# A change to a kernel

A Trainium2 kernel in raw Bass. Each change is traced through the code before it is run; then its result is given, and at the end why.

## The inputs

From the reference program:

~~~python
D_MODEL = 2048
BATCH = 1
SEQ = 256
DEPTH = 1
N_BRANCH = 4
BRANCH_WIDTH = D_MODEL // 4
LRU_WIDTH = BRANCH_WIDTH
LRU_BLOCKS = 8
LRU_BLOCK_DIM = LRU_WIDTH // LRU_BLOCKS
LRU_CONV = 4
LRU_C = 8.0
POOL_WIDTH = BRANCH_WIDTH
POOL_WINDOWS = (2, 4, 8, 16)
POOL_GROUPS = 4
POOL_GROUP_DIM = POOL_WIDTH // POOL_GROUPS
SCONV_WIDTH = BRANCH_WIDTH
SCONV_K = 3
ATTN_HEADS = 8
HEAD_DIM = BRANCH_WIDTH // ATTN_HEADS
ATTN_WIDTH = ATTN_HEADS * HEAD_DIM
Q_BLOCK = 128
D_FF = 4 * D_MODEL
EPS = 1e-6
IN_SIZES = (LRU_WIDTH, POOL_WIDTH, 3 * SCONV_WIDTH, 3 * ATTN_WIDTH, ATTN_HEADS, N_BRANCH * D_MODEL)
N_IN = sum(IN_SIZES)
HEAD_DIM_2 = 64
A_HEADS = 8
A_WIDTH = A_HEADS * HEAD_DIM_2
DILATED_PAIRS = ((128, 1), (512, 4), (2048, 16))
B_WIDTH = 512
CONV_WIDTH = 31
C_Q_HEADS = 16
C_KV_HEADS = 2
C_WIDTH = C_Q_HEADS * HEAD_DIM_2
C_WINDOW = 128
MIX_WIDTH = A_WIDTH + B_WIDTH + C_WIDTH
IN_WIDTH = sum(IN_WIDTHS)
D_FF_2 = -(-(8 * D_MODEL) // (3 * 256)) * 256
BLOCK = 128
def setup_inputs(seed=0):
    out = dict(first_inputs(seed))
    for name, value in second_inputs(seed + 1).items():
        if name != "x":
            out[name + "_2"] = value
    return out
def setup_inputs(seed=0):
    import zlib
    import numpy as np
    out = dict(_drawn_inputs(seed))
    spreads = {}
    factors = {'lru_br': 8.0,
     'lru_bi': 8.0,
     'q_norm_g': 4.522,
     'k_norm_g': 4.631,
     'norm1_g_2': 8.0,
     'a_q_g_2': 8.0,
     'a_k_g_2': 8.0,
     'conv_b_2': 26.001,
     'conv_ln_g_2': 45.395,
     'conv_ln_b_2': 43.936,
     'c_q_g_2': 8.0,
     'c_k_g_2': 8.0,
     'c_sinks_2': 129.716,
     'norm2_g_2': 6.291}
    for name, (base, spread) in spreads.items():
        noise = np.random.default_rng([zlib.crc32(name.encode()), seed]).standard_normal(out[name].shape)
        drawn = base * np.exp(spread * noise) if base else spread * noise
        out[name] = __import__('jax').numpy.asarray(drawn.astype(out[name].dtype))
    for name, factor in factors.items():
        out[name] = (out[name] * factor).astype(out[name].dtype)
    return out
~~~

## The kernel

This version passes the check below. Parts that the changes do not touch are left out, as marked.

~~~python
from contextlib import ExitStack
import numpy as np
import concourse.bass as bass
from concourse import mybir
F32 = mybir.dt.float32
F32R = mybir.dt.float32r
I32 = mybir.dt.int32
ALU = mybir.AluOpType
ACT = mybir.ActivationFunctionType
AX = mybir.AxisListType
P = 128
T = 256
MT = T // P
D = 2048
KT = D // P
NW = 512
UK = 4
UN = KT // UK
RAW = 4
SPL = 2
HV = 2
W = 512
CT = W // P
NB = 4
HEADS = 8
HD = 64
# ... lines 27 to 41 left out
NPAR = 46
B_QG, B_KG, B_AQG, B_AKG, B_CQG, B_CKG, B_FB, B_SINK = 0, 64, 128, 192, 256, 320, 384, 392
NBC = 408
READERS = (
# ... lines 46 to 52 stand in the diff
    + ("AD" * 4 + "DDDD") * 2
)
GROUPS = [(0, (0, 2, 4, 6)), (0, (1, 3, 5, 7)), (1, (0, 2)), (1, (4, 6)), (1, (1, 3)), (1, (5, 7))]
K_DIL, K_CONV, K_WIN0, K_WIN1 = 0, 4, 8, 12
CH2_LOOP = 4
CH2_FIRST = FF2 // NW - 2 * CH2_LOOP
def readers_before(run, who):
    return READERS[:run].count(who)
def blocks_of(group):
    tile, heads = group
    return [(h, kt) for h in heads for kt in range(tile + 1)]
def build(nc, t, out):
    ctx = ExitStack()
    with ctx:
        sem = lambda name: ctx.enter_context(nc.semaphore(name))
        base = -(-nc.sbuf_base // 32) * 32
        room = (nc.sbuf_usable_end - base) // KB - 1
        ctx.enter_context(nc.sbuf_tensor("arena", [P, room * 256], F32))
        def at(name, kb, shape, dtype=F32):
            return nc.alloc_sbuf_tensor_at(name, shape, dtype, offset=base + int(kb * KB))
        raw = at("raw", 0, [P, RAW, UK, NW])
        whi = at("whi", 32, [P, SPL, UK, NW], F32R)
        wlo = at("wlo", 48, [P, SPL, UK, NW], F32R)
        opA_hi = at("opA_hi", 64, [P, KT, T], F32R)
# ... lines 77 to 86 stand in the diff
        tri = at("tri", c0 + 0.5, [P, P])
        ones = at("ones", c0 + 1, [P, P])
        mask = at("mask", c0 + 1.5, [P, T])
        par = at("par", c0 + 2.5, [P, CT, NPAR])
        bcast = at("bcast", c0 + 3.25, [P, NBC])
        f_raw = at("f_raw", c0 + 5, [P, KT, HEADS])
        steps = at("steps", c0 + 8, [P, 16], I32)
        f_hi = at("f_hi", c0 + 5.5, [P, KT, HEADS], F32R)
        f_lo = at("f_lo", c0 + 6, [P, KT, HEADS], F32R)
# ... lines 96 to 98 left out
        used = [0]
        def small(n):
            used[0] += n
            assert used[0] <= 384
# ... lines 103 to 108 stand in the diff
        recip_count = small(16 * CT).rearrange("p (g t) -> p g t", g=CT)
        negmax, rowsum, rinv = small(16), small(16), small(16)
        hsum, hroot, hinv = small(16), small(16), small(16)
        rows_par = at("rows_par", 156, [P, W])
# ... lines 113 to 139 left out
        acc = ctx.enter_context(nc.psum_tensor("acc", [P, 2, MT, NW], F32))
        tp = ctx.enter_context(nc.psum_tensor("tp", [P, 2, NW], F32))
        sd = ctx.enter_context(nc.psum_tensor("sd", [P, 2, NW], F32))
# ... lines 143 to 181 left out
        lo_split = sem("lo_split")
        units_used = sem("units_used")
        read_act = sem("read_act")
        read_dve = sem("read_dve")
        turned = sem("turned")
        op_hi = sem("op_hi")
        op_lo = sem("op_lo")
        staged = sem("staged")
# ... lines 190 to 195 stand in the diff
        dve_own, pool_own = sem("dve_own"), sem("pool_own")
        consts, pads = sem("consts"), sem("pads")
        rc_ready = sem("rc_ready")
# ... lines 199 to 212 left out
        f_split, f_mm, f_tok, f_abs, f_exp, f_log, f_cum, cum_mm = [
            sem("f_" + n) for n in ("split", "mm", "tok", "abs", "exp", "log", "cum", "cumm")]
# ... lines 215 to 232 left out
        class Chain:
# ... lines 234 to 239 left out
            def need(self, n):
                self.eng.wait_ge(self.s, n)
            def done(self, ins):
                self.need(self.mark(ins))
# ... lines 244 to 253 left out
        def load_unit(eng, group, j, w, kt, col, cols=NW):
            if not (isinstance(group, int) and group == 0):
                eng.wait_ge(lo_split, group * (UN * HV) + (j - RAW + 1) * HV)
            src = w[:, kt:kt + UK, col:col + cols] if isinstance(col, int) else w[:, kt:kt + UK, bass.ds(col, cols)]
            eng.dma_start(raw[:, j, :, 0:cols], src).then_inc(landed[j], 16)
        halves = [slice(h * (UK // HV), (h + 1) * (UK // HV)) for h in range(HV)]
        def hi_unit(eng, group, j, cols=NW):
            eng.wait_ge(landed[j], group * 16 + 16)
            if not (isinstance(group, int) and group == 0 and j < SPL):
                eng.wait_ge(units_used, group * UN + j - SPL + 1)
            for half in range(HV):
                k = halves[half]
                eng.activation(whi[:, j % SPL, k, 0:cols], raw[:, j, k, 0:cols], ACT.Copy).then_inc(hi_split, 1)
        def lo_unit(eng, group, j, cols=NW):
            for half in range(HV):
                k = halves[half]
                eng.wait_ge(hi_split, group * (UN * HV) + j * HV + half + 1)
                eng.tensor_tensor(wlo[:, j % SPL, k, 0:cols], raw[:, j, k, 0:cols],
                                  whi[:, j % SPL, k, 0:cols].bitcast(F32), ALU.subtract).then_inc(lo_split, 1)
        def unit_products(eng, group, j, pair, hi, lo, kt, first, last, cols=NW, mid=None):
            s = j % SPL
            for i in range(UK):
                if mid and i == UK // HV:
                    mid()
                if i % (UK // HV) == 0:
                    eng.wait_ge(lo_split, group * (UN * HV) + j * HV + i // (UK // HV) + 1)
                for m in range(MT):
                    o = acc[:, pair, m, 0:cols]
                    a_hi = hi[:, kt + i, m * P:(m + 1) * P]
                    a_lo = lo[:, kt + i, m * P:(m + 1) * P]
                    eng.matmul(o, a_hi, whi[:, s, i, 0:cols], start=first and i == 0, stop=False)
# ... lines 285 to 290 stand in the diff
            who = READERS[run - 2]
            count = readers_before(run - 1, who)
            step = runs_a if who == "A" else runs_d
            eng.wait_ge(read_act if who == "A" else read_dve, count * MT + (i * (step * MT) if step else 0))
        def turn(eng, src, before):
            for m in range(MT):
                if not (isinstance(before, int) and before == 0):
                    eng.wait_ge(op_lo, before + m - 1)
                for c in range(CT):
                    tr = eng.transpose(tp[:, m, c * P:(c + 1) * P], src(m, c), ident[:, :])
# ... lines 301 to 307 stand in the diff
            for m in range(MT):
                eng.wait_ge(op_hi, before + m + 1)
                eng.tensor_tensor(lo[:, kt:kt + CT, m * P:(m + 1) * P],
                                  tp[:, m].rearrange("p (c t) -> p c t", c=CT),
                                  hi[:, kt:kt + CT, m * P:(m + 1) * P].bitcast(F32),
                                  ALU.subtract).then_inc(op_lo, 1)
# ... lines 314 to 319 stand in the diff
        LOOP2_RUNS, LOOP2_UNITS = 12, 12 * UN
        OUT2 = ([(k, n + m, k == K_CONV, k == K_WIN0) for n in (0, 2) for k in (K_CONV, K_WIN0) for m in range(2)]
                + [(k, n, True, True) for k in (K_WIN1, K_DIL) for n in range(UN)])
# ... lines 323 to 375 left out
        MIX_KT = {1: K_WIN0, 2: K_WIN1, 3: K_DIL}
# ... lines 377 to 382 left out
        def chunk(n, width=NW):
            return slice(n * width, (n + 1) * width) if isinstance(n, int) else bass.ds(n * width, width)
# ... lines 385 to 387 left out
        def _(sp):
# ... lines 389 to 470 left out
            for n in range(UN):
                for m in range(MT):
                    sp.wait_ge(read_dve, (READERS.count("D") - UN + n) * MT + m + 1)
                    sp.dma_start(out[0, m * P:(m + 1) * P, chunk(n)], xres[:, m, chunk(n)]).then_inc(stored, 16)
            sp.wait_ge(stored, UN * MT * 16)
        @block.gpsimd
        def _(pool):
# ... lines 478 to 502 left out
            for g in range(CT):
# ... lines 504 to 511 left out
                pool.tensor_tensor(xpT[:, g, PP:], dst[:, PP:], xpT[:, g, PP:], ALU.subtract).then_inc(pooled, 1)
# ... lines 513 to 515 left out
            pool.tensor_scalar(lru_om[:, :, :], lru_om[:, :, :], -1.0, 1.0, ALU.mult, ALU.add).then_inc(asq_ready, 1)
            pool.wait_ge(g_ready, CT)
            pool.tensor_tensor(lru_g[:, :, :], lru_g[:, :, :], lru_u[:, :, :], ALU.mult).then_inc(gu_ready, 1)
            def head_squares(before):
                pool.wait_ge(read_act, readers_before(HEAD1.index(IN_Q) + before + 1, "A") * MT)
                pool.tensor_tensor(lru_om[:, :, :].rearrange("p c t -> p (c t)"),
                                   stage[:, :, :].rearrange("p m n -> p (m n)"),
                                   stage[:, :, :].rearrange("p m n -> p (m n)"), ALU.mult).then_inc(head_sq, 1)
# ... lines 524 to 530 left out
            def merge(n):
                for k in range(1, NB):
                    run = R_GATE0 + n * 2 * NB + NB + k
                    pool.wait_ge(read_dve, readers_before(run + 1, "D") * MT)
                    if k > 1:
                        pool.wait_ge(merged_ready, n * (NB - 1) + k - 1)
                    pool.tensor_tensor(xres[:, :, chunk(n)], xres[:, :, chunk(n)], stage[:, :, :],
                                       ALU.add).then_inc(merged_ready, 1)
            for n in range(UN):
                merge(n)
            def gained(run, n, gain=gainB):
                pool.wait_ge(read_dve, readers_before(run + 1, "D") * MT)
# ... lines 543 to 560 stand in the diff
            pool.memset(hT[:, :, 0:CP], 0.0).then_inc(pads2, 1)
            n0 = own.mark(pool.memset(win_mask[:, :], 0.0))
            pool.iota(dist[:, 0, :], pattern=[[-1, P]], base=NW, channel_multiplier=1).then_inc(masks_raw, 1)
            pool.iota(dist[:, 1, :], pattern=[[-1, P]], base=NW, channel_multiplier=1).then_inc(masks_raw, 1)
# ... lines 565 to 578 left out
            pool.tensor_tensor(dil_mask[:, 0:P], near[:, :], far[:, :], ALU.add).then_inc(masks_ready, 1)
            def head2_squares(n):
                run, src, _, _, width = NORMS2[n]
                pool.wait_ge(read_act, readers_before(R_HEAD2 + run + 1, "A") * MT)
# ... lines 583 to 593 left out
            pool.wait_ge(read_act, readers_before(R_HEAD2 + 2, "A") * MT)
            pool.tensor_tensor(stage[:, :, :], u_sb[:, :, :], sig_sb[:, :, :], ALU.mult).then_inc(glu_ready, 1)
# ... lines 596 to 598 left out
            for c in (2, 3):
                pool.tensor_scalar(yT[:, c, :], hT[:, c, 0:T], par[:, c, R_CONV2:R_CONV2 + 1],
                                   par[:, c, R_CONV2B:R_CONV2B + 1], ALU.mult, ALU.add).then_inc(tap_first, 1)
            def add_taps(k0, k1):
                for k in range(k0, k1):
                    for c in (2, 3):
# ... lines 605 to 610 left out
                        pool.tensor_tensor(yT[:, c, :], yT[:, c, :], product, ALU.add).then_inc(tap_added, 1)
# ... lines 612 to 623 left out
            head2_gain(3)
            head2_squares(4)
            head2_gain(4)
# ... lines 627 to 633 stand in the diff
            def evac(run, out, func=ACT.Copy, done=None, cols=NW):
# ... lines 635 to 642 stand in the diff
                act.activation(out, tp[0:rows, n % 2].rearrange("p (c t) -> p c t", c=CT), ACT.Copy).then_inc(side_read, 1)
            def channel_copy(n, dst, pad):
                for m in range(MT):
                    side_copy(n + m, dst[:, :, pad + m * P:pad + (m + 1) * P])
            def norm_squares(norm, n):
# ... lines 648 to 650 left out
                for m in range(MT):
                    act.activation(junk[:, m, :], xres[:, m, chunk(n)], ACT.Square,
# ... lines 653 to 669 left out
            def copy_probsT(a, g):
# ... lines 671 to 673 left out
                act.activation(a.probsT[:, :], sd[:, 1, :], ACT.Copy).then_inc(pT_ready, 1)
# ... lines 675 to 693 left out
            def side(s):
                if s == 3:
                    act.wait_ge(f_in, 16)
                    act.activation(f_hi[:, :, :], f_raw[:, :, :], ACT.Copy).then_inc(f_split, 1)
                if s == 4:
                    act.wait_ge(rstd_done, 1)
                    evac(0, lambda m: stage[:, m, :])
                    act.wait_ge(par_turned, 1)
                    act.activation(par[:, :, :], sd[:, 0, 0:CT * NPAR].rearrange("p (c r) -> p c r", c=CT),
                                   ACT.Copy).then_inc(par_ready, 1)
                if s == 5:
                    act.wait_ge(f_mm, 1)
                    act.activation(f_heads[0:HEADS, :], sd[0:HEADS, 1, 0:T], ACT.Copy).then_inc(f_rows, 1)
                if s == 6:
                    act.wait_ge(f_mm, 2)
                    for m in range(MT):
                        act.activation(ftok[:, m * HEADS:(m + 1) * HEADS], sd[:, 1, T + m * HEADS:T + (m + 1) * HEADS],
                                       ACT.Copy, scale=rstd[:, m:m + 1]).then_inc(f_tok, 1)
# ... lines 712 to 746 left out
                if s == 25:
                    act.wait_ge(h_ready, CT)
                    act.activation(opB_hi[:, 0:CT, :], lru_u[:, :, :], ACT.Copy).then_inc(y_hi, 1)
# ... lines 750 to 760 left out
                if s == 31:
                    act.wait_ge(sc_gated, 1)
                    act.activation(opB_hi[:, 2 * CT:3 * CT, :], lru_z[:, :, :], ACT.Copy).then_inc(y_hi, 1)
# ... lines 764 to 789 left out
            def merged_hi(c):
                turned_hi(act, T_MERGED + c * MT, opA_hi, c * CT)
                act.dma_start(xres[:, :, chunk(c)],
                              t["x"][0].rearrange("(m p) d -> p m d", p=P)[:, :, chunk(c)]).then_inc(x_back[c], 16)
# ... lines 794 to 807 left out
            for n in range(UN):
                for j in range(UN):
# ... lines 810 to 812 left out
                    if n and j == 0:
                        act.wait_ge(read_dve, readers_before(R_OUT + n, "D") * MT)
                        norm_squares(1, n - 1)
                    if n and j == 2:
                        turned_hi(act, T_XN2 + (n - 1) * MT, opB_hi, (n - 1) * CT)
            for c in range(UN):
                for j in range(UN):
                    hi_unit(act, G_UP0 + c, j)
                    if j == 0 and c == 0:
# ... lines 822 to 838 stand in the diff
                    for j in range(UN):
# ... lines 840 to 856 stand in the diff
                    if n and j == 2:
                        turned_hi(act, T_XN3 + (n - 1) * MT, opB_hi, (n - 1) * CT)
            def evac2(r, out, func=ACT.Copy):
                evac(R_HEAD2 + r, out, func, (G_HEAD2 + r + 1) * UN, head2_cols(HEAD2[r]))
            def tp_copy(name, out, func=ACT.Copy):
                b, n = tp_use(name)
                act.wait_ge(tp_full[b], n + 1)
                act.activation(out, tp[:, b].rearrange("p (c t) -> p c t", c=CT), func).then_inc(tp_free[b], 1)
            def mix_turned_hi(name, a, m):
                b, n = tp_use(name)
                act.wait_ge(tp_full[b], n + 1)
                kt = MIX_KT[a]
                act.activation(opA_hi[:, kt:kt + CT, m * P:(m + 1) * P], tp[:, b].rearrange("p (c t) -> p c t", c=CT),
                               ACT.Copy).then_inc(mix_hi, 1)
# ... lines 871 to 873 left out
            def side2(s):
                if s == 0:
                    act.wait_ge(read_dve, readers_before(R_HEAD2, "D") * MT)
# ... lines 877 to 903 left out
                if s == 31:
                    act.activation(opA_hi[:, K_CONV:K_CONV + CT, :], silT[:, :, :], ACT.Copy).then_inc(conf_hi, 1)
# ... lines 906 to 931 left out
                if s % UN == 0 and 0 < s <= 8 * UN:
                    r = s // UN - 1
                    if r == 0:
                        act.wait_ge(rstd_done, 3)
# ... lines 936 to 969 left out
            for i in range(2):
                for r in range(LOOP2_RUNS):
                    for j in range(UN):
# ... lines 973 to 976 left out
                        if r % 2 == 0 and 1 <= c <= CH2_LOOP and j == 2:
                            before = T_HID2 + (CH2_FIRST + c - 1) * MT
                            turned_hi(act, i * (CH2_LOOP * MT) + before, opA_hi, (c - 1) * CT)
        @block.tensor
        def _(pe):
            def products(group, run, j, hi, lo, kt, mid=None):
                if j == 0:
                    pair_free(pe, run)
                unit_products(pe, group, j, run % 2, hi, lo, kt, j == 0, j == UN - 1, mid=mid)
            def stage_operand(c, before, staged_by):
                pe.wait_ge(staged, staged_by)
                turn(pe, lambda m, b: stage[:, m, b * P:(b + 1) * P], before)
# ... lines 989 to 1003 left out
            def lru_products(w):
                for c in range(CT):
                    mm = pe.matmul(sd[:, c // 2, (c % 2) * T:(c % 2 + 1) * T], w[:, c, :], lru_u[:, c, :],
                                   start=True, stop=True)
                mm.then_inc(lru_mm, 1)
            def qk(a, g):
# ... lines 1010 to 1013 left out
                for i, h in enumerate(heads):
                    mm = pe.matmul(sd[:, 0, i * width:(i + 1) * width], a.q(h)[:, tile * P:(tile + 1) * P],
# ... lines 1016 to 1024 left out
            def pv(a, g):
                tile = GROUPS[g][0]
                pe.wait_ge(pT_ready, a.first + g + 1)
                for b, (h, kt) in enumerate(blocks_of(GROUPS[g])):
                    mm = pe.matmul(a.out(tile)[:, h * HD:(h + 1) * HD], a.probsT[:, b * P:(b + 1) * P],
# ... lines 1030 to 1042 left out
            def side(s):
# ... lines 1044 to 1049 left out
                if s == 3:
                    pe.wait_ge(f_split, 2)
                    for kt in range(KT):
# ... lines 1053 to 1055 left out
                        mm = pe.matmul(o, f_hi[:, kt, :], opA_lo[:, kt, :], start=False, stop=kt == KT - 1)
# ... lines 1057 to 1082 left out
                if s == 16:
                    pe.wait_ge(read_dve, 2)
                    stage_turn(4)
                if s == 20:
                    pe.wait_ge(read_act, 8)
                    stage_turn(6)
                if s == 24:
                    pe.wait_ge(pooled, CT)
                    pe.wait_ge(g_ready, CT)
                    for c in range(CT):
                        mm = pe.matmul(sd[:, c // 2, (c % 2) * T:(c % 2 + 1) * T], pw_sb[:, c, :],
                                       xpT[:, c, PP:], start=True, stop=True)
                    mm.then_inc(pool_mm, 1)
# ... lines 1096 to 1111 left out
            def xn_ready(j, before=T_XN):
                pe.wait_ge(op_lo, before + (j + 1) * MT)
# ... lines 1114 to 1124 left out
            for k in range(NB):
                if k == 0:
                    pe.wait_ge(y_lo, 6)
                if k == NB - 1:
                    pe.wait_ge(op_lo, T_MERGED)
# ... lines 1130 to 1147 left out
            gate_turn(2, last=True)
            for n in range(UN):
                for j in range(UN):
                    if n == 0:
                        xn_ready(j, T_MERGED)
                    products(G_OUT + n, R_OUT + n, j, opA_hi, opA_lo, UK * j)
                    if n == 0 and j == 0:
                        merged_turn(3)
                    if n and j == 0:
                        stage_operand(n - 1, T_XN2 + (n - 1) * MT, n * MT)
            for c in range(UN):
# ... lines 1159 to 1194 stand in the diff
                    pe.wait_ge(tp_free[b], n)
                for c, x in enumerate(blocks):
                    tr = pe.transpose(tp[:, b, c * P:(c + 1) * P], x, ident[:, :])
# ... lines 1198 to 1212 left out
            def pv_wait(a):
                def wait(g):
                    tile = GROUPS[g][0]
                    pe.wait_ge(tp_free[0], tp_use(f"o{a.set}{tile}")[1])
                    if a.set == 3:
                        pe.wait_ge(read_act, readers_before(R_HEAD2 + len(HEAD2), "A") * MT)
# ... lines 1219 to 1225 stand in the diff
                        tp_turn(f"h{m}", quarters(stage[:, m, :]))
                if s in TURNS2:
                    qk_turn(*TURNS2[s])
# ... lines 1229 to 1238 left out
                    tp_turn(f"n{s - 28}", quarters(y_tok[:, s - 28, :]))
                if s in MIX2:
                    mix_turn(*MIX2[s])
# ... lines 1242 to 1248 stand in the diff
                if s == LAST_MIX:
                    mix_turn("mix31", 3, 1)
                for a in attentions[1:]:
                    attention_mid(a, s)
            for r, col in enumerate(HEAD2):
                for j in range(UN):
                    if r == 0:
                        xn_ready(j, T_XN3)
                    if j == 0:
                        pair_free(pe, R_HEAD2 + r)
                    unit_products(pe, G_HEAD2 + r, j, r % 2, opB_hi, opB_lo, UK * j, j == 0, j == UN - 1, head2_cols(col),
                                  lambda: mid2(r * UN + j))
                    side2(r * UN + j)
            for u, (kt, n, first, last) in enumerate(OUT2):
                run = R_OUT2 + (u - UN if u >= 2 * UN else n)
# ... lines 1264 to 1272 left out
            def hidden_turn(before, run, i=0):
                pe.wait_ge(read_dve, i * (2 * CH2_LOOP * MT) + readers_before(run + 1, "D") * MT)
# ... lines 1275 to 1295 left out
            for i in range(2):
                for r in range(LOOP2_RUNS):
                    pairs = r < 2 * CH2_LOOP
                    c = r // 2
                    before = T_HID2 + CH2_FIRST * MT
                    for j in range(UN):
                        if j == 0:
                            pair_free(pe, R_LOOP2 + r, i, CH2_LOOP, 2 * CH2_LOOP)
                        if r == 2 * CH2_LOOP:
                            pe.wait_ge(op_lo, i * (CH2_LOOP * MT) + before + (j + 1) * MT)
# ... lines 1306 to 1310 left out
        def _(dve):
            own = Chain(dve, dve_own)
            def first_gained(j):
                dve.wait_ge(x_in[j], 32)
                dve.tensor_tensor(x_gained[:, :, chunk(j)], xres[:, :, chunk(j)],
                                  gainB[:, chunk(j)].unsqueeze(1).to_broadcast([P, MT, NW]), ALU.mult).then_inc(xg_done, 1)
            def mean_square(norm):
                dve.wait_ge(sq_done, (norm + 1) * UN * MT)
                own.done(dve.tensor_reduce(msq[:, :], sumsq[:, :, :], AX.X, ALU.add))
                dve.tensor_scalar(msq[:, :], msq[:, :], 1.0 / D, EPS, ALU.mult, ALU.add).then_inc(msq_done, 1)
            def inverse_rms(norm):
                dve.wait_ge(rms_done, norm + 1)
                dve.reciprocal(rstd[:, :], rms[:, :]).then_inc(rstd_done, 1)
# ... lines 1324 to 1384 left out
            def normalise(a, tile):
                cols = slice(tile * HEADS, (tile + 1) * HEADS)
# ... lines 1387 to 1397 left out
            def attention_side(a, s):
                s = s - A0[a.set]
                if a.sinks and s in (4, 8):
                    tile = int(s == 8)
                    cols = slice(tile * HEADS, (tile + 1) * HEADS)
# ... lines 1403 to 1408 left out
            def side(s):
# ... lines 1410 to 1471 left out
                if s == 23:
# ... lines 1473 to 1475 left out
                    for c in range(CT):
                        dve.tensor_tensor_scan(lru_u[:, c, :], lru_r[:, c, :], lru_p[:, c, :], 0.0, ALU.mult,
                                               ALU.add).then_inc(h_ready, 1)
# ... lines 1479 to 1485 left out
                if s == 26:
                    taps(lru_z, zT, R_SC, 2, 3, SC_TAPS, sc_ready)
                    dve.wait_ge(y_hi, 1)
                    dve.tensor_tensor(opB_lo[:, 0:CT, :], lru_u[:, :, :], opB_hi[:, 0:CT, :].bitcast(F32),
                                      ALU.subtract).then_inc(y_lo, 1)
                if s == 27:
                    head_scale(0, q_aug, B_QG)
                if s == 28:
                    dve.wait_ge(y_hi, 1 + CT)
                    for c in range(CT):
                        dve.scalar_tensor_tensor(opB_lo[:, CT + c, :], sd[:, c // 2, (c % 2) * T:(c % 2 + 1) * T],
                                                 par[:, c, R_PSCALE:R_PSCALE + 1],
                                                 opB_hi[:, CT + c, :].bitcast(F32), ALU.mult, ALU.subtract).then_inc(y_lo, 1)
# ... lines 1499 to 1502 left out
                if s == 32:
                    dve.wait_ge(y_hi, 2 + CT)
                    dve.tensor_tensor(opB_lo[:, 2 * CT:3 * CT, :], lru_z[:, :, :], opB_hi[:, 2 * CT:3 * CT, :].bitcast(F32),
                                      ALU.subtract).then_inc(y_lo, 1)
# ... lines 1507 to 1509 left out
            def branch_part(n, k, run, done, i=0):
                dve.wait_ge(units_used, done)
                gates_before = (readers_before(R_GATE0, "A") + k + 1) * MT
                dve.wait_ge(read_act, i * (NB * MT) + gates_before)
                if k:
                    before = k - 1 if k > 1 else 0
                    if k > 1 or not isinstance(i, int) or i:
                        dve.wait_ge(merged_ready, i * (NB - 1) + before)
                for m in range(MT):
                    dve.tensor_tensor(stage[:, m, :] if k else xres[:, m, chunk(n)], acc[:, run % 2, m, :],
                                      gates[:, k, m, :], ALU.mult).then_inc(read_dve, 1)
# ... lines 1521 to 1543 left out
            def merged_lo(c):
                turned_lo(dve, T_MERGED + c * MT, opA_hi, opA_lo, c * CT)
            def gate_turn(i, last=False):
                for k in range(NB + 1):
                    for j in range(UN):
                        lo_unit(dve, G_LOOP + k + i * 5, j)
                        if last and k == NB and j >= 2:
                            merged_lo(j - 2)
                        if k == 0 and j == 0:
                            branch_part(i, NB - 1, R_LOOP - 1, i * (5 * UN) + G_LOOP * UN, i)
                        if k == NB and j:
                            branch_part(i + 1, j - 1, R_LOOP + NB + j - 1, i * (5 * UN) + (G_LOOP + NB) * UN + j, i + 1)
# ... lines 1556 to 1561 stand in the diff
                    dve.tensor_tensor(xres[:, m, chunk(n)], acc[:, run % 2, m, :], xres[:, m, chunk(n)],
                                      ALU.add).then_inc(read_dve, 1)
            for n in range(UN):
                for j in range(UN):
# ... lines 1566 to 1570 left out
                    if n and j == 0:
                        dve.wait_ge(x_back[n - 1], 16)
                        add_to_x(R_OUT + n - 1, n - 1, (G_OUT + n) * UN)
                    if n and j == 2:
                        turned_lo(dve, T_XN2 + (n - 1) * MT, opB_hi, opB_lo, (n - 1) * CT)
            for c in range(UN):
                for j in range(UN):
                    lo_unit(dve, G_UP0 + c, j)
                    if j == 0 and c == 0:
                        dve.wait_ge(x_back[3], 16)
# ... lines 1581 to 1607 stand in the diff
            def conv_taps(k0, k1):
                for k in range(k0, k1):
                    for c in (0, 1):
                        w, x = par[:, c, R_CONV2 + k:R_CONV2 + k + 1], hT[:, c, k:k + T]
                        if k == 0:
                            ins = dve.tensor_scalar(yT[:, c, :], x, w, par[:, c, R_CONV2B:R_CONV2B + 1], ALU.mult, ALU.add)
                        else:
                            own.need(conv_marks[c])
                            ins = dve.scalar_tensor_tensor(yT[:, c, :], x, w, yT[:, c, :], ALU.mult, ALU.add)
# ... lines 1617 to 1625 left out
            def mix_turned_lo(name, a, m):
                b, n = tp_use(name)
                kt, tokens = MIX_KT[a], slice(m * P, (m + 1) * P)
                dve.wait_ge(mix_hi, [x for x in TP1 if x.startswith("mix")].index(name) + 1)
                dve.tensor_tensor(opA_lo[:, kt:kt + CT, tokens], tp[:, b].rearrange("p (c t) -> p c t", c=CT),
                                  opA_hi[:, kt:kt + CT, tokens].bitcast(F32), ALU.subtract).then_inc(tp_free[b], 1)
            def side2(s):
# ... lines 1633 to 1639 stand in the diff
                    turned_lo(dve, T_XN3 + 3 * MT, opB_hi, opB_lo, 3 * CT)
                if s == 4:
                    dve.wait_ge(masks_raw, 2)
                    own.mark(dve.tensor_scalar(dist[:, 0, :], dist[:, 0, :], 3, None, ALU.bitwise_and))
# ... lines 1644 to 1647 left out
                    own.done(dve.tensor_scalar(far[:, :], mult4[:, :], -NEG, NEG, ALU.mult, ALU.add))
                    dve.scalar_tensor_tensor(near[:, :], mult16[:, :], float(np.log(1.5)), near[:, :],
                                             ALU.mult, ALU.add).then_inc(mults_ready, 1)
                    dve.scalar_tensor_tensor(far[:, :], mult16[:, :], float(np.log(2)), far[:, :],
                                             ALU.mult, ALU.add).then_inc(mults_ready, 1)
# ... lines 1653 to 1663 left out
                if s in (13, 17, 21, 25, 29):
# ... lines 1665 to 1669 left out
                    dve.tensor_scalar(hsum[:, :], hsum[:, :], 1.0 / HD, EPS, ALU.mult, ALU.add).then_inc(h2_sum, 1)
# ... lines 1671 to 1677 left out
                if s == 26:
# ... lines 1679 to 1684 left out
                    dve.tensor_scalar(bn_var[:, :].unsqueeze(2), bn2[:, :, 1:2], EPS, None, ALU.add).then_inc(ln_var, 1)
                if s == 28:
                    dve.wait_ge(ln_root, 1)
                    own.done(dve.reciprocal(bn_inv[:, :], bn_root[:, :]))
                    for m in range(MT):
                        dve.tensor_scalar(y_tok[:, m, :], y_tok[:, m, :], bn2[:, m, 0:1], bn_inv[:, m:m + 1],
                                          ALU.subtract, ALU.mult).then_inc(ln_done, 1)
                if s == 31:
                    dve.wait_ge(conf_hi, 1)
                    dve.tensor_tensor(opA_lo[:, K_CONV:K_CONV + CT, :], silT[:, :, :],
                                      opA_hi[:, K_CONV:K_CONV + CT, :].bitcast(F32), ALU.subtract).then_inc(conf_lo, 1)
# ... lines 1696 to 1717 left out
            def hidden(run, done, i=0):
                dve.wait_ge(units_used, done)
                dve.wait_ge(read_act, i * (CH2_LOOP * MT) + readers_before(run, "A") * MT)
                for m in range(MT):
                    dve.scalar_tensor_tensor(stage[:, m, :], acc[:, run % 2, m, :], rstd[:, m:m + 1], silu_gate[:, m, :],
                                             ALU.mult, ALU.mult).then_inc(read_dve, 1)
# ... lines 1724 to 1742 left out
            for i in range(2):
                for r in range(LOOP2_RUNS):
                    c = r // 2
                    for j in range(UN):
# ... lines 1747 to 1755 left out
                        if j == 2 and r % 2 == 0 and 1 <= c <= CH2_LOOP:
                            before = T_HID2 + (CH2_FIRST + c - 1) * MT
# ... lines 1758 to 1772 left out
~~~

## The check

Each version is built for the chip and then run in the instruction-level simulator with its race detector on. The run must end, and the outputs must be finite and agree with the reference within bounds. A version can fail by a data race, a semaphore race, a deadlock, NaN or inf, wrong values, a read of memory that it has not written, or a refusal by the build. The simulator fills memory that was never written with NaN and refuses most reads of bytes that still belong to an earlier tile.

## Change 1, to the kernel above

~~~diff
--- before.py
+++ after.py
@@ -46,7 +46,7 @@
     "AAADAAAA"
     + ("AAAA" + "DDDD") * 4
     + "DDDD"
-    + "AAAA" + ("DDDD" + "AAAA") * 3 + "DDDD"
+    + "DDDD" * 8
     + "AAAAAAAA"
     + "DDDD" * 3
     + "AD" * 3 + "DDDD"
@@ -77,10 +77,13 @@
         opA_lo = at("opA_lo", 80, [P, KT, T], F32R)
         opB_hi = at("opB_hi", 96, [P, KT, T], F32R)
         opB_lo = at("opB_lo", 112, [P, KT, T], F32R)
+        opB_both = at("opB_both", 96, [P, 2, KT, T], F32R)
         xres = at("xres", 128, [P, MT, D])
         stage = at("stage", 144, [P, MT, NW])
         gainB = at("gainB", 148, [P, D])
         gates = at("gates", 156, [P, NB, MT, NW])
+        hidT = at("hidT", 144, [P, CT, T])
+        hid_low = at("hid_low", 156, [P, CT, T])
         x_gained = at("x_gained", 96, [P, MT, D])
         c0 = 172
         ident = at("ident", c0, [P, P])
@@ -103,6 +106,7 @@
             return smalls[:, used[0] - n:used[0]]
         sumsq = small(8).rearrange("p (m c) -> p m c", m=MT)
         msq, rms, rstd = small(2), small(2), small(2)
+        rstd_sq = small(2)
         ftok = small(16)
         sp_neg, sp_abs, sp_e, sp_t, sp_r, sp_s, sp_s2, sp_p, logf = [small(16) for _ in range(9)]
         l_neg, l_abs, l_e, l_t, l_r, l_s, l_s2, l_p, l_c, l_c2 = [small(4) for _ in range(10)]
@@ -190,6 +194,7 @@
         x_in = [sem(f"x_in{j}") for j in range(UN)]
         x_back = [sem(f"x_back{j}") for j in range(UN)]
         gain_in = [sem(f"gain_in{n}") for n in range(1, 4)]
+        hidden_low, hidden_ready = sem("hidden_low"), sem("hidden_ready")
         sq_done = sem("sq_done")
         xg_done = sem("xg_done")
         msq_done, rms_done, rstd_done = sem("msq_done"), sem("rms_done"), sem("rstd_done")
@@ -285,6 +290,25 @@
                     eng.matmul(o, a_hi, wlo[:, s, i, 0:cols], start=False, stop=False)
                     mm = eng.matmul(o, a_lo, whi[:, s, i, 0:cols], start=False, stop=last and i == UK - 1)
             mm.then_inc(units_used, 1)
+        def up_bank(group, c):
+            if c < MT:
+                return acc[:, group % 2, c, :]
+            return (sd, tp)[group % 2][:, c - MT, :]
+        def up_products(eng, group, j):
+            s = j % SPL
+            for i in range(UK):
+                if i % (UK // HV) == 0:
+                    eng.wait_ge(lo_split, group * (UN * HV) + j * HV + i // (UK // HV) + 1)
+                kt, last = UK * j + i, j == UN - 1 and i == UK - 1
+                for c in range(CT):
+                    o, cols = up_bank(group, c), slice(c * P, (c + 1) * P)
+                    if last:
+                        eng.matmul(o[:, 0:T], wlo[:, s, i, cols], opB_hi[:, kt, :], start=False, stop=False)
+                    mm = eng.matmul(o.rearrange("p (v t) -> p v t", v=2), whi[:, s, i, cols], opB_both[:, :, kt, :],
+                                    start=j == 0 and i == 0, stop=last)
+                    if not last:
+                        mm = eng.matmul(o[:, 0:T], wlo[:, s, i, cols], opB_hi[:, kt, :], start=False, stop=False)
+            mm.then_inc(units_used, 1)
         def pair_free(eng, run, i=0, runs_a=0, runs_d=0):
             if run < 2:
                 return
@@ -301,7 +325,7 @@
                 tr.then_inc(turned, 1)
         def turned_hi(eng, before, hi, kt):
             for m in range(MT):
-                eng.wait_ge(turned, before + m + 1)
+                eng.wait_ge(turned, turns(before) + m + 1)
                 eng.activation(hi[:, kt:kt + CT, m * P:(m + 1) * P],
                                tp[:, m].rearrange("p (c t) -> p c t", c=CT), ACT.Copy).then_inc(op_hi, 1)
         def turned_lo(eng, before, hi, lo, kt):
@@ -314,6 +338,8 @@
         G_GATE0, G_LOOP, G_OUT, G_UP0, G_DLOOP, G_DLAST = 8, 13, 28, 32, 36, 60
         R_GATE0, R_LOOP, R_OUT, R_UP0, R_DLOOP, R_DLAST = 8, 16, 40, 44, 48, 72
         T_XN, T_YD, T_MERGED, T_XN2, T_HID, T_XN3 = 0, 8, 10, 18, 26, 58
+        def turns(before):
+            return before if before <= T_HID else before - (T_XN3 - T_HID)
         G_HEAD2, G_OUT2, G_PAIR0, G_LOOP2 = 64, 72, 76, 85
         R_HEAD2, R_OUT2, R_PAIR0, R_DOWN0, R_LOOP2 = 76, 84, 96, 102, 106
         T_XN4, T_HID2 = 66, 74
@@ -543,18 +569,9 @@
                 for m in range(MT):
                     pool.tensor_tensor(stage[:, m, :], xres[:, m, chunk(n)], gain[:, chunk(n)],
                                        ALU.mult).then_inc(staged, 1)
-            def squares(run, i=0):
-                for m in range(MT):
-                    pool.wait_ge(read_act, i * (UN * MT) + readers_before(run, "A") * MT + m + 1)
-                    pool.tensor_tensor(stage[:, m, :], stage[:, m, :], stage[:, m, :], ALU.mult).then_inc(staged, 1)
             pool.wait_ge(gain_in[0], 16)
             for n in range(UN):
                 gained(R_OUT + n, n)
-            for c in range(UN):
-                squares(R_UP0 + c)
-            for i in range(3):
-                for c in range(UN):
-                    squares(R_DLOOP + UN + c, i)
             pool.wait_ge(gain_in[1], 16)
             for n in range(UN):
                 gained(R_DLAST + n, n)
@@ -627,7 +644,7 @@
             pool.wait_ge(gain_in[2], 16)
             for n in range(UN):
                 if n:
-                    pool.wait_ge(turned, T_XN4 + n * MT)
+                    pool.wait_ge(turned, turns(T_XN4) + n * MT)
                 gained(R_OUT2 + 2 * UN + n, n, gain2)
         @block.scalar
         def _(act):
@@ -635,8 +652,18 @@
                 act.wait_ge(units_used, UN * (run + 1) if done is None else done)
                 for m in range(MT):
                     act.activation(out(m), acc[:, run % 2, m, 0:cols], func, scale=rstd[:, m:m + 1]).then_inc(read_act, 1)
-            def relu_evac(run, done):
-                evac(run, lambda m: stage[:, m, :], ACT.Relu, done)
+            def hidden_copy(run, group):
+                act.wait_ge(units_used, group * UN)
+                if run:
+                    act.wait_ge(hidden_ready, run * 2)
+                pair = (group - 1) % 2
+                for h, banks in enumerate((acc[:, pair], (sd, tp)[pair])):
+                    act.activation(hid_low[:, 2 * h:2 * h + 2, :], banks[:, :, T:2 * T], ACT.Copy).then_inc(hidden_low, 1)
+            def hidden_hi(run, c):
+                for h in range(2):
+                    act.wait_ge(hidden_ready, run * 2 + h + 1)
+                    act.activation(opA_hi[:, c * CT + 2 * h:c * CT + 2 * h + 2, :], hidT[:, 2 * h:2 * h + 2, :],
+                                   ACT.Copy).then_inc(op_hi, 1)
             def side_copy(n, out):
                 act.wait_ge(side_turned, n + 1)
                 rows = out.shape[0]
@@ -822,17 +849,15 @@
                         act.wait_ge(read_dve, readers_before(R_UP0, "D") * MT)
                         norm_squares(1, 3)
                         norm_root(1)
-                    if j == 0 and c == 1:
-                        act.wait_ge(rstd_done, 2)
-                    if j == 0 and c:
-                        relu_evac(R_UP0 + c - 1, (G_UP0 + c) * UN)
                     if j == 3 and c == 1:
                         act.wait_ge(staged, 4 * MT)
                         act.dma_start(gainB[:, :], t["norm1_g_2"][0].partition_broadcast(P)).then_inc(gain_in[1], 16)
                     if j == 2 and c == 0:
                         turned_hi(act, T_XN2 + 3 * MT, opB_hi, 3 * CT)
-                    if j == 2 and c:
-                        turned_hi(act, T_HID + (c - 1) * MT, opA_hi, (c - 1) * CT)
+                    if j == 0 and c:
+                        hidden_copy(c - 1, G_UP0 + c)
+                    if j == 1 and c:
+                        hidden_hi(c - 1, c - 1)
             for i in range(3):
                 for r in range(2 * UN):
                     g = i * 8 + (G_DLOOP + r)
@@ -840,17 +865,16 @@
                         hi_unit(act, g, j)
                         up = UN - 1 if r == 0 else r - UN - 1
                         if up >= 0 and j == 0:
-                            relu_evac(R_DLOOP + r - 1, i * (8 * UN) + (G_DLOOP + r) * UN)
-                        if up >= 0 and j == 2:
-                            before = T_HID + (up if r == 0 else UN + up) * MT
-                            turned_hi(act, i * (UN * MT) + before, opA_hi, up * CT)
+                            hidden_copy(i * UN + (up if r == 0 else UN + up), i * 2 * UN + G_DLOOP + r)
+                        if up >= 0 and j == 1:
+                            hidden_hi(i * UN + (up if r == 0 else UN + up), up)
             for n in range(UN):
                 for j in range(UN):
                     hi_unit(act, G_DLAST + n, j)
                     if n == 0 and j == 0:
-                        relu_evac(R_DLAST - 1, G_DLAST * UN)
-                    if n == 0 and j == 2:
-                        turned_hi(act, T_HID + (4 * UN - 1) * MT, opA_hi, 3 * CT)
+                        hidden_copy(4 * UN - 1, G_DLAST)
+                    if n == 0 and j == 1:
+                        hidden_hi(4 * UN - 1, 3)
                     if n and j == 0:
                         act.wait_ge(read_dve, readers_before(R_DLAST + n, "D") * MT)
                         norm_squares(2, n - 1)
@@ -1159,36 +1183,31 @@
                 for j in range(UN):
                     if c == 0:
                         xn_ready(j, T_XN2)
-                    products(G_UP0 + c, R_UP0 + c, j, opB_hi, opB_lo, UK * j)
                     if j == 0:
-                        if c == 0:
-                            stage_operand(3, T_XN2 + 3 * MT, 4 * MT)
-                        else:
-                            stage_operand(c - 1, T_HID + (c - 1) * MT, (4 + c) * MT)
+                        pair_free(pe, R_UP0 + c)
+                    up_products(pe, G_UP0 + c, j)
+                    if j == 0 and c == 0:
+                        stage_operand(3, T_XN2 + 3 * MT, 4 * MT)
             for i in range(3):
                 for r in range(2 * UN):
                     down = r < UN
                     for j in range(UN):
                         if j == 0:
-                            pair_free(pe, R_DLOOP + r, i, UN, UN)
+                            pair_free(pe, R_DLOOP + r + i * 2 * UN)
                         if r == 0:
                             pe.wait_ge(op_lo, i * (UN * MT) + T_HID + (j + 1) * MT)
-                        unit_products(pe, i * (2 * UN) + G_DLOOP + r, j, r % 2, opA_hi if down else opB_hi,
-                                      opA_lo if down else opB_lo, UK * j, j == 0, j == UN - 1)
-                        if j == 0 and r == 0:
-                            stage_operand(3, i * (UN * MT) + (T_HID + 3 * MT), i * (UN * MT) + 8 * MT)
-                        if j == 0 and r > UN:
-                            c = r - UN - 1
-                            stage_operand(c, i * (UN * MT) + (T_HID + (4 + c) * MT), i * (UN * MT) + (9 + c) * MT)
+                        if down:
+                            unit_products(pe, i * (2 * UN) + G_DLOOP + r, j, r % 2, opA_hi, opA_lo, UK * j,
+                                          j == 0, j == UN - 1)
+                        else:
+                            up_products(pe, i * (2 * UN) + G_DLOOP + r, j)
             for n in range(UN):
                 for j in range(UN):
                     if n == 0:
                         xn_ready(j, T_HID + 12 * MT)
                     products(G_DLAST + n, R_DLAST + n, j, opA_hi, opA_lo, UK * j)
-                    if n == 0 and j == 0:
-                        stage_operand(3, T_HID + 15 * MT, 20 * MT)
                     if n and j == 0:
-                        stage_operand(n - 1, T_XN3 + (n - 1) * MT, (20 + n) * MT)
+                        stage_operand(n - 1, T_XN3 + (n - 1) * MT, (4 + n) * MT)
             def tp_turn(name, blocks):
                 b, n = tp_use(name)
                 if n:
@@ -1219,7 +1238,7 @@
                 return wait
             def side2(s):
                 if s == 0:
-                    stage_operand(3, T_XN3 + 3 * MT, 24 * MT)
+                    stage_operand(3, T_XN3 + 3 * MT, 8 * MT)
                 if s == 8:
                     pe.wait_ge(glu_ready, 1)
                     for m in range(MT):
@@ -1242,7 +1261,7 @@
                 for a in attentions[1:]:
                     attention_side(a, s, qk_wait(a), pv_wait(a))
                 if 45 <= s < 49:
-                    stage_operand(s - 45, T_XN4 + (s - 45) * MT, (25 + s - 45) * MT)
+                    stage_operand(s - 45, T_XN4 + (s - 45) * MT, (9 + s - 45) * MT)
             def mid2(s):
                 if s in MID_TURNS2:
                     qk_turn(*MID_TURNS2[s])
@@ -1556,6 +1575,29 @@
             for i in range(2):
                 gate_turn(i)
             gate_turn(2, last=True)
+            def hidden_squares(run, group):
+                pair = (group - 1) % 2
+                for h, banks in enumerate((acc[:, pair], (sd, tp)[pair])):
+                    dve.wait_ge(hidden_low, run * 2 + h + 1)
+                    dve.tensor_tensor(hidT[:, 2 * h:2 * h + 2, :], banks[:, :, 0:T], hid_low[:, 2 * h:2 * h + 2, :],
+                                      ALU.add).then_inc(read_dve, 1)
+                for h in range(2):
+                    x = hidT[:, 2 * h:2 * h + 2, :]
+                    dve.wait_ge(read_dve, (readers_before(R_UP0 + run_of(run), "D")) * MT + h + 1)
+                    dve.scalar_tensor_tensor(x, x, 0.0, x, ALU.max, ALU.mult).then_inc(hidden_ready, 1)
+            def run_of(up):
+                return up // UN * (2 * UN) + up % UN
+            def hidden_lo(run, c):
+                for h in range(2):
+                    dve.wait_ge(op_hi, T_HID + run * MT + h + 1)
+                    k = slice(c * CT + 2 * h, c * CT + 2 * h + 2)
+                    dve.tensor_tensor(opA_lo[:, k, :], hidT[:, 2 * h:2 * h + 2, :], opA_hi[:, k, :].bitcast(F32),
+                                      ALU.subtract).then_inc(op_lo, 1)
+            def add_scaled(run, n, done):
+                dve.wait_ge(units_used, done)
+                for m in range(MT):
+                    dve.scalar_tensor_tensor(xres[:, m, chunk(n)], acc[:, run % 2, m, :], rstd_sq[:, m:m + 1],
+                                             xres[:, m, chunk(n)], ALU.mult, ALU.add).then_inc(read_dve, 1)
             def add_to_x(run, n, done):
                 dve.wait_ge(units_used, done)
                 for m in range(MT):
@@ -1581,27 +1623,35 @@
                         add_to_x(R_UP0 - 1, 3, G_UP0 * UN)
                         mean_square(1)
                         inverse_rms(1)
+                        dve.wait_ge(rstd_done, 2)
+                        own.done(dve.tensor_tensor(rstd_sq[:, :], rstd[:, :], rstd[:, :], ALU.mult))
                     if j == 2 and c == 0:
                         turned_lo(dve, T_XN2 + 3 * MT, opB_hi, opB_lo, 3 * CT)
-                    if j == 2 and c:
-                        turned_lo(dve, T_HID + (c - 1) * MT, opA_hi, opA_lo, (c - 1) * CT)
+                    if j == 0 and c:
+                        hidden_squares(c - 1, G_UP0 + c)
+                    if j == 1 and c:
+                        hidden_lo(c - 1, c - 1)
             for i in range(3):
                 for r in range(2 * UN):
                     for j in range(UN):
                         lo_unit(dve, i * (2 * UN) + (G_DLOOP + r), j)
                         up = UN - 1 if r == 0 else r - UN - 1
-                        if j == 2 and up >= 0:
-                            before = T_HID + (up if r == 0 else UN + up) * MT
-                            turned_lo(dve, i * (UN * MT) + before, opA_hi, opA_lo, up * CT)
+                        number = i * UN + (up if r == 0 else UN + up)
+                        if j == 0 and up >= 0:
+                            hidden_squares(number, i * 2 * UN + G_DLOOP + r)
+                        if j == 1 and up >= 0:
+                            hidden_lo(number, up)
                         if j == 0 and 1 <= r <= UN:
-                            add_to_x(R_DLOOP + r - 1, r - 1, i * (8 * UN) + (G_DLOOP + r) * UN)
+                            add_scaled(R_DLOOP + r - 1 + i * 2 * UN, r - 1, i * (8 * UN) + (G_DLOOP + r) * UN)
             for n in range(UN):
                 for j in range(UN):
                     lo_unit(dve, G_DLAST + n, j)
-                    if n == 0 and j == 2:
-                        turned_lo(dve, T_HID + 15 * MT, opA_hi, opA_lo, 3 * CT)
+                    if n == 0 and j == 0:
+                        hidden_squares(4 * UN - 1, G_DLAST)
+                    if n == 0 and j == 1:
+                        hidden_lo(4 * UN - 1, 3)
                     if n and j == 0:
-                        add_to_x(R_DLAST + n - 1, n - 1, (G_DLAST + n) * UN)
+                        add_scaled(R_DLAST + n - 1, n - 1, (G_DLAST + n) * UN)
                     if n and j == 2:
                         turned_lo(dve, T_XN3 + (n - 1) * MT, opB_hi, opB_lo, (n - 1) * CT)
             conv_marks = [0] * CT
@@ -1633,7 +1683,7 @@
                 for a in attentions[1:]:
                     attention_side(a, s)
                 if s == 0:
-                    add_to_x(R_DLAST + 3, 3, (G_DLAST + 4) * UN)
+                    add_scaled(R_DLAST + 3, 3, (G_DLAST + 4) * UN)
                     mean_square(2)
                     inverse_rms(2)
                 if s == 2:
~~~

### Trace

1. Hunks in order.
- READERS: runs 44 to 75 become all "D".
- `opB_both` at 96 KiB, `hidT` at 144, `hid_low` at 156.
- `rstd_sq = small(2)`; semaphores `hidden_low`, `hidden_ready`.
- `up_bank`/`up_products`: acc pair plus `sd` or `tp`.
- `turns()` shifts `turned` counts; `turned_hi` uses it.
- Pool: `squares` and its calls removed; the XN4 wait shifted.
- ACT: `relu_evac` becomes `hidden_copy`/`hidden_hi`.
- PE: `up_products`, hidden turns removed, `staged` counts lowered.
- DVE: `hidden_squares`, `hidden_lo`, `add_scaled`, `rstd_sq`.

2. Reader table. The old part holds 32 runs, and `"DDDD" * 8` also holds 32. With R_UP0 = 44, run 44 stays first and R_HEAD2 = 76 stays put. `hidden_squares` adds two to `read_dve` per up run, one per h, and `add_scaled` adds two, which is MT per run. DVE order in the loop is r=0 squares(3), r=1..4 `add_scaled` 48..51, r=5..7 squares(4..6), so increments come in run order.

3. New addresses. `opB_hi` is 16·256·4 = 16 KiB from 96 and `opB_lo` starts at 112, so `opB_both[:, 0]` and `[:, 1]` are exactly these two. `hidT` is 4·256·4 = 4 KiB, the bytes of `stage`, ending where `gainB` starts at 148. `hid_low` covers the first 4 KiB of `gates`. None reaches past existing tensors.

4. `small(2)`: the printed sums are 8 + 6 + 2 + 16 + 144 + 40 + 64 + 96 = 376 of 384. Any `small` calls in lines 113 to 139 are left out, so the total cannot be formed; this stays a residual risk of a build assertion.

5. `up_products` arithmetic. The moving operand `opB_both[:, :, kt, :]` is 2 × 256 = 512 columns, and the output is 512 fp32, one 2 KiB bank, within the Trainium skill's PSUM page rule. The first matmul for each bank has `start=True` and covers the whole bank; `wlo` then adds into columns 0:T. For the last k, `wlo` goes first and the full-bank matmul carries `stop`. Does the sum agree? Columns 0:T hold (whi + wlo)·hi and T:2T hold whi·lo; adding them gives the former three products, transposed with FF columns on partitions.

6. Hidden layout. Chunk c is weight columns c·128; h=0 takes acc banks (chunks 0, 1) and h=1 takes `sd`/`tp` (chunks 2, 3). `hidden_hi` writes `opA_hi` at c·CT + 2h, the right K tiles, with tokens along the free axis as the former transposes gave.

7. Scaling. `max(x,0)*x` is relu squared. A positive rstd per token moves out as rstd², and `add_scaled` uses `rstd_sq[:, m:m + 1]` on token partitions of the down output. The DVE waits `rstd_done` 2 before the square and `own.done` waits for it, so every later reader sees it; `rstd` itself changes only at `inverse_rms(2)`, after the last `add_scaled`.

8. PSUM ownership. Group 32 uses acc pair 0 and `sd`; 33 uses pair 1 and `tp`. Is `tp` still being read from the XN2 turn when group 33 starts? Its `pair_free` covers only run 43. However, PE at c=0, j=3 waits `xn_ready(3, T_XN2)`, op_lo >= 26, incremented by the last `turned_lo`. Thus `tp` is free. First use of `sd` follows the attention work, whose last reads are partly in left-out lines; the `y_lo` wait of 6 at k=0 lies before it.

9. Reuse and banks. Down group 36 (run 48) waits the count through run 46, both h, so pair 0 and `sd` are read out. Up group 40 waits run 50; `sd` of group 34 was drained before. ACT reads are covered because DVE's `hidden_low` wait precedes its `read_dve`. While DVE reads acc for h=0, ACT copies `sd`/`tp`; for h=1 both ACT copies are done. PE meanwhile writes the other parity. No bank has two engines on it.

10. Numbers by hand. First: `hidden_copy(0, 33)` waits units_used 132, groups 0..32 complete. Middle, i=1, r=0: number = 7, group argument 44, source group 43, pair 1; `run_of(7)` = 11 gives run 55 = R_DLOOP + 7. Last: number 15, group argument 60, source 59, pair 1; `run_of(15)` = 27 gives run 71. The self-wait `readers_before(run)*MT + h + 1` is exactly that h's increment, so the in-place op reads landed data.

11. `op_hi`/`op_lo`: 26 before up run 0, two per run, 16 runs, 58 = T_XN3. Down r=0 waits 26 + 8i + 2(j+1); run 3 ends at 34, as j=3 needs. DLAST waits 52..58. `turned` lost 32 and `turns(58)` = 26, so XN3 waits 27, 28. `staged` lost 32: gained OUT gives 8, DLAST n=1 wants 10, side2 wants 16, XN4 wants 18. Each agrees. Left-out waits on these semaphores cannot be checked.

12. Overwrites. `hidT` first overwrites `stage` at c=1; PE's last stage turn was ordered through turned and op_hi to DVE. The next `hidden_squares` overwrites `hidT` after `hidden_lo` has waited for both op_hi. `hid_low` is rewritten only after `hidden_ready` reaches 2·run, past DVE's reads. Pool's `gained(R_DLAST)` writes `stage` after `read_dve` from `add_scaled(72)`, later on DVE than `hidden_lo(15)`. `opA_hi` chunk 0 is rewritten at r=5 after units_used of group 40, when all downs are finished.

13. The removed Pool squares carried `read_act` waits and `staged` increments; both users are gone or shifted. The `tp` turns at DLAST n=1 wait op_lo 57 and 58, after `hidden_lo(15)`, so group 59's `tp` is already read.

14. Deadlock at r=0: ACT does `hi_unit` 0, copy, `hi_unit` 1, `hidden_hi`; DVE does `lo_unit` 0, squares, `lo_unit` 1, `hidden_lo`. Slots 0 and 1 need only the previous group's units. PE r=0, j=0 needs op_lo 28, already reached at c=1. `hi_unit` 2 needs PE's j=0. Every wait has an earlier producer.

15. Operands: each DVE op has one PSUM input at most, ACT reads PSUM to SBUF, and Pool touches SBUF only. These are legal placements.

16. The forecast is a pass. The riskiest new access is `tp` as an accumulator in group 33, closed by `xn_ready(3, T_XN2)`; what remains open is the unseen part of the `small` total and left-out counters.

Verdict before the run: it passes the check (chance of passing: 77 in 100).

### Result

The version read memory that it had not written, or went out of bounds.

~~~text
RuntimeError: Attempt to read data for sbuf tensor opB_both_56 (id: 14) accessed memory that's potentially conflicting with
  - opB_hi_54 (line 72, 
~~~

## Trying a fix

The message says that a read through `opB_both_56` touches bytes that conflict with `opB_hi_54`; id 14 belongs to `opB_both`, line 72 to `opB_hi`'s entry, and the list is cut after that line number. The change makes `opB_both` a third tensor at 96 KiB. Its 2·16·256·4 bytes are 32 KiB: the first 16 KiB are `opB_hi`, the rest `opB_lo`. `turned_hi` and `turned_lo` write only through those two names, while `up_products` reads `opB_both[:, :, kt, :]`, a tensor that nothing ever wrote. Equal addresses do not hand the bytes over. A repair has to make writer and reader use one tensor. Making the two halves views of it mends every writer at once and keeps the 512-column matmul. `hidT` and `hid_low` are written and read under their own names, so they lack this slip.

~~~diff
--- before.py
+++ after.py
@@ -76,7 +76,7 @@
         opA_hi = at("opA_hi", 64, [P, KT, T], F32R)
         opA_lo = at("opA_lo", 80, [P, KT, T], F32R)
-        opB_hi = at("opB_hi", 96, [P, KT, T], F32R)
-        opB_lo = at("opB_lo", 112, [P, KT, T], F32R)
         opB_both = at("opB_both", 96, [P, 2, KT, T], F32R)
+        opB_hi = opB_both[:, 0]
+        opB_lo = opB_both[:, 1]
         xres = at("xres", 128, [P, MT, D])
         stage = at("stage", 144, [P, MT, NW])
~~~

All operand writes now land in `opB_both`, which `up_products` reads, and addresses, shapes and counts stay as they were. Printed uses only slice the halves and bitcast the slices, which views allow, as with the slices of `smalls`. The new risks are a left-out use that needs a tensor rather than a view, and a left-out tensor laid over one half. The up and down phases behind the first read have not run yet, so a second fault may show. A pass is likelier than not. Chance of passing: 72 in 100.

The patched version passed the check.

The run confirms that the refused read came from the separate allocation, and that the parts behind it, untested until then, pass as well. The patched version was not run on a chip. The patch only quiets the check: addresses, instructions and waits stay the same, and the program does what it did before. It gives up nothing of the change, and the printed lines show no other place to mend.

## Why change 1 failed

The rule that decides the case is in the check's own text: most reads of bytes that still belong to an earlier tile are refused. Before the change, the printed products read `opB_hi` and `opB_lo` under the names through which `turned_hi` and `turned_lo` had filled them, so writer and reader shared one owner.

Only the checker objects. `at` passes a plain offset, the two halves lie exactly at 96 and 112 KiB, and `xn_ready(j, T_XN2)` orders the reads after the writes. The failing version on a chip: not run.

The trace in hindsight. Step 3 went wrong. It said "`opB_both[:, 0]` and `[:, 1]` are exactly these two", and closed on matching addresses. It assumed that equal bytes mean equal contents to the checker. The question left out was who writes `opB_both` under that name before `up_products` reads it.

Step 16 then ranked `tp` as the riskiest new access, though the wait it quotes does close that place. The riskiest access was the moving operand of step 5, checked there only for column count and arithmetic. The recounted numbers, 376 of 384, 132 units, runs 55 and 71, and the `turns` and `staged` shifts, hold. The patched version keeps all of them and passes.

To carry over. When a change adds a second allocated tensor over bytes that other tensors fill, check that the last write of those bytes before each read under the new name was made under that name; a slice of one allocation passes this check where a separate allocation at the same offset is refused.
